# Modulated transformer block with differential attention, latent attention and gated feed-forward

A Trainium2 kernel in Tile, and a series of changes to it. Each change is traced through the code, then its result is given.

The kernel runs one transformer block over 1024 rows: modulation columns from `ada`, normalised and transposed input `hT`, projections, two kinds of attention, `w_out`, and a gated feed-forward built from block products. Most fp32 matmul operands are split into a high and a low part, and `mm3` sums three matmuls per product in PSUM. Weights pass through `Stream` objects, whose `pump`, `need`, `allow` and `ahead` decide where in the code each load and each split is emitted. Nearly all large SBUF tiles share tag `s` with `NBUF` = 49 slots, while PSUM has `ND` = 2 double-bank tiles of tag `d` and four one-bank tiles of tag `b`. Most spills and the section results are postponed by `defer` and released by `tick`, and tile dependencies order the engines.

## The inputs

The reference program's inputs, by name, type and shape:

~~~text
x: float32 [1, 1024, 1024]
c: float32 [1, 1024]
w_ada: float32 [1, 1024, 6144]
b_ada: float32 [1, 6144]
g_mix: float32 [1, 1024]
w_in: float32 [1, 1024, 2240]
lambda_q1: float32 [1, 64]
lambda_k1: float32 [1, 64]
lambda_q2: float32 [1, 64]
lambda_k2: float32 [1, 64]
g_diff_out: float32 [1, 128]
g_q_lat: float32 [1, 384]
w_q_up: float32 [1, 384, 768]
g_kv_lat: float32 [1, 256]
w_kv_up: float32 [1, 256, 1024]
w_out: float32 [1, 1024, 1024]
g_ffn: float32 [1, 1024]
w_ffn_gate: float32 [1, 1024, 2816]
w_ffn_up: float32 [1, 1024, 2816]
w_ffn_down: float32 [1, 2816, 1024]
g_final: float32 [1024]
~~~

## The kernel

This version passes the check below. Parts that the changes do not touch are left out, as marked.

~~~python
from contextlib import ExitStack
import numpy as np
import concourse.bass as bass
import concourse.tile as tile
from concourse import mybir
F32 = mybir.dt.float32
F32R = mybir.dt.float32r
AF = mybir.ActivationFunctionType
ALU = mybir.AluOpType
P = 128
S = 1024
D = 1024
KT = 8
NF = 22
EPS = 1e-6
SLOPES = [0.25, 0.0625, 0.015625, 0.00390625]
MLA_SCALE = 192 ** -0.5
NBUF = 49
LT = 4
PD = 1
DSP = 2
ALLOW = [(6, 'rope'), (15, ('qup', 2)), (25, ('kvup', 1)), (34, None)]
SPILL = 'gpsimd'
DS = 4
ND = 2
LA = 5
PUMP = (2, 2)
LC = 1
KEEP = [(n, (0, b)) for n in ("qn", "kn", "qp") for b in range(2)]
LEAD = 2
COMB = lambda h, i: i < 5 or i%2
ND0 = 3
WOE = [('vector', 'gpsimd', None), ('vector', 'gpsimd', None), ('vector', 'gpsimd', None), ('vector', 'gpsimd', None), ('gpsimd', 'vector', None), ('gpsimd', 'vector', None), ('gpsimd', 'vector', None), ('gpsimd', 'vector', None)]
WOL = {-9: 0, -8: 1, -7: 2, -3: 3, 2: 5, 4: 7}
WOD = {1: [0], 3: [1], 5: [2]}
AL = {6: 0, 7: 2}
FILL0 = (1, 1, 1, 1)
LEAD2 = 4
GSP = 'gpsimd'
AHEAD = 4
DN = 4
LV = 2
NFILL = 20
GQ = 18
GK = 3
LA0 = 2
QRE = 'gpsimd'
ORD0 = [(1, 1), (0, 1), (0, 2), (1, 2), (0, 2), (0, 0), (0, 0), (0, 0), (1, 0), (1, 0), (1, 0), (1, 0)]
IT0 = (0, 4, 1, 2, 3, 5, 6, 7)
NLATE = 1
class Stream:
    def __init__(self, ahead):
        self.items = []
        self.index = {}
        self.d = 0
        self.p = 0
        self.ahead = ahead
        self.end = 0
    def allow(self, name=None):
        self.end = len(self.items) if name is None else self.index[name] + 1
    def add(self, name, dma, prep):
        self.index[name] = len(self.items)
        self.items.append((dma, prep))
    def load(self, n=1):
        for _ in range(n):
            if self.d < len(self.items):
                self.items[self.d][0]()
                self.d += 1
    def pump(self, n=1):
        for _ in range(n):
            if self.p >= self.end:
                return
            while self.d <= self.p:
                self.load()
            self.items[self.p][1]()
            self.p += 1
            while self.d < min(self.p + self.ahead, self.end):
                self.load()
    def need(self, name):
        self.end = max(self.end, self.index[name] + 1)
        while self.p <= self.index[name]:
            self.pump()
def emit(ctx, tc, a, out, dbg=None, rec=None):
    nc = rec or tc.nc
    con = ctx.enter_context(tc.tile_pool(name="con", bufs=1))
    sp = ctx.enter_context(tc.tile_pool(name="sp", bufs=1))
    sm = ctx.enter_context(tc.tile_pool(name="sm", bufs=1))
    pp = ctx.enter_context(tc.tile_pool(name="pp", bufs=1, space=bass.MemoryType.PSUM))
    dr = ctx.enter_context(tc.tile_pool(name="dr", bufs=1, space=bass.MemoryType.DRAM))
    cnt = [0]
    def nm(s):
        cnt[0] += 1
        return f"{s}_{cnt[0]}"
    def slot(shape, dt, name):
        n = nm(name)
        if rec:
            rec.alloc(n)
        return sp.tile([P] + list(shape), dt, name=n, tag="s", bufs=NBUF)
    def psd():
        return pp.tile([P, 2, 512], F32, name=nm("psd"), tag="d", bufs=ND)
    def psb():
        return pp.tile([P, 512], F32, name=nm("psb"), tag="b", bufs=8 - 2 * ND)
    def small(w, name, bufs=6):
        return sm.tile([P, w], F32, name=nm(name), tag=name, bufs=bufs)
    def f(ap):
        return ap.bitcast(F32)
# ... lines 107 to 111 left out
    def defer(n, fn):
        deferred.append([n, fn])
    def tick():
        for e in deferred:
            e[0] -= 1
        ready = [e for e in deferred if e[0] <= 0]
        deferred[:] = [e for e in deferred if e[0] > 0]
        for e in ready:
            e[1]()
    def flush():
        while deferred:
            tick()
    def sub(eng, o, x, y):
        eng.tensor_tensor(out=o, in0=x, in1=y, op=ALU.subtract)
    def split(raw, hi, lo, eng=None, heng=None):
        if heng is None:
            nc.scalar.copy(hi, raw)
        else:
            heng.tensor_copy(hi, raw)
        sub(eng or nc.vector, lo, raw, f(hi))
    vecs = slot([1024], F32, "vecs")
    ld(out=vecs[:78, 0:128], in_=a["vecs"])
    ident = con.tile([P, P], F32, name="ident")
    ld(out=ident, in_=a["ident"])
    ones = con.tile([P, P], F32, name="ones")
    nc.vector.memset(ones, 1.0)
    mhalf = con.tile([P, 8], F32, name="mhalf")
    nc.vector.memset(mhalf, -0.5)
    warm = con.tile([P, 1], F32, name="warm")
    nc.scalar.activation(warm, ones[:, 0:1], AF.Silu)
    V = con.tile([P, 78], F32, name="V")
    V1 = con.tile([P, 48], F32, name="V1")
    cact = con.tile([P, 8], F32, name="cact")
    acol = con.tile([P, 2, 8], F32, name="acol")
    fcol = con.tile([P, 2, 8], F32, name="fcol")
    g08 = con.tile([P, 1], F32, name="g08")
    rsd = con.tile([P, 4, 8], F32, name="rsd")
    rs1 = con.tile([P, 4, 8], F32, name="rs1")
    neglam = con.tile([P, 1], F32, name="neglam")
    xr = {}
    def load_x(t):
        xr[t] = slot([1024], F32, "x")
        ld(out=xr[t], in_=a["x"][t * P:(t + 1) * P, :])
    tmp = psb()
    nc.tensor.transpose(tmp[:, 0:78], vecs[:78, 0:128], ident[:78, :78])
    nc.vector.tensor_copy(V, tmp[:, 0:78])
    nc.vector.tensor_scalar(out=V1, in0=V[:, 8:56], scalar1=1.0, scalar2=None, op0=ALU.add)
    nc.vector.tensor_scalar(out=g08, in0=V[:, 77:78], scalar1=0.8, scalar2=None, op0=ALU.mult)
    nc.scalar.activation(cact, V[:, 0:8], AF.Silu)
    def bcol(sec, j):
        return V[:, 8 + 8 * sec + j:9 + 8 * sec + j]
    def b1col(sec, j):
        return V1[:, 8 * sec + j:8 * sec + j + 1]
    def rstd_of(ss, n, w=1, out_=None):
        r = out_ if out_ is not None else small(w, "rstd")
        nc.gpsimd.tensor_scalar(out=r, in0=ss, scalar1=1.0 / n, scalar2=EPS, op0=ALU.mult, op1=ALU.add)
        nc.gpsimd.tensor_tensor(out=r, in0=r, in1=mhalf[:, 0:w], op=ALU.pow)
        return r
    adar = {}
    W = {}
    def load_ada(k):
        adar[k] = [slot([4, 256], F32, "ada") for _ in range(2)]
        for q in range(2):
            ld(out=adar[k][q], in_=a["ada_a"][k, :, q * 4:(q + 1) * 4, :])
    def ada_cols(k):
        acc = slot([2, 256], F32, "acc")
        for kt in range(8):
            src = adar[k][kt // 4][:, kt % 4, :]
            c = cact[:, kt:kt + 1]
            if kt < 2:
                nc.vector.tensor_scalar(out=acc[:, kt, :], in0=src, scalar1=c, scalar2=None, op0=ALU.mult)
            else:
                nc.vector.scalar_tensor_tensor(out=acc[:, kt % 2, :], in0=src, scalar=c, in1=acc[:, kt % 2, :],
                                               op0=ALU.mult, op1=ALU.add)
        nc.vector.tensor_tensor(out=acc[:, 0, :], in0=acc[:, 0, :], in1=acc[:, 1, :], op=ALU.add)
        ps = psb()
        for s in range(2):
            mm(ps[:, s:s + 1], lhsT=acc[:, 0, s * 128:(s + 1) * 128], rhs=ones[:, 0:1], start=True, stop=True)
        nc.vector.scalar_tensor_tensor(out=acol[:, 0, k:k + 1], in0=ps[:, 0:1], scalar=b1col(1, k),
                                       in1=V[:, 56 + k:57 + k], op0=ALU.add, op1=ALU.mult)
        nc.vector.tensor_tensor(out=acol[:, 1, k:k + 1], in0=ps[:, 1:2], in1=bcol(0, k), op=ALU.add)
        del adar[k]
    raws = {}
    def witem(st, name, src, shape, eng=None, split_=None, view=None):
        def dma():
            raws[name] = slot(shape, F32, "raw")
            ld(out=raws[name], in_=src)
        def prep():
            hi = slot(shape, F32R, "whi")
            lo = slot(shape, F32R, "wlo")
            split(raws[name], hi, lo, eng)
            W[name] = (hi, lo)
            del raws[name]
        st.add(name, dma, prep)
    load_ada(0)
    for t in range(4):
        load_x(t)
    st = Stream(3)
    win = a["w_in"]
    for k in range(8):
        st.add(("ada", k), (lambda k=k: load_ada(k)) if k else (lambda: None), lambda k=k: ada_cols(k))
        witem(st, ("s0", k), win[k * P:(k + 1) * P, 0:1024], [1024], nc.gpsimd)
    for t in range(4, 8):
        st.add(("x", t), lambda t=t: load_x(t), lambda t=t: x_norm(t))
    accs = {}
    def ada_items(sec, done):
        for kt in range(8):
            def dma(kt=kt):
                raws[("ad", sec, kt)] = slot([1024], F32, "adr")
                ld(out=raws[("ad", sec, kt)], in_=a["w_ada"][kt * P:(kt + 1) * P, sec * 1024:(sec + 1) * 1024])
            def prep(kt=kt):
                src = raws.pop(("ad", sec, kt))
                c = cact[:, kt:kt + 1]
                if kt == 0:
                    accs[sec] = slot([1024], F32, "acc")
                    nc.vector.tensor_scalar(out=accs[sec], in0=src, scalar1=c, scalar2=None, op0=ALU.mult)
                else:
                    nc.vector.scalar_tensor_tensor(out=accs[sec], in0=src, scalar=c, in1=accs[sec],
                                                   op0=ALU.mult, op1=ALU.add)
                if kt == 7:
                    acc = accs.pop(sec)
                    defer(3, lambda: done(acc))
            st.add(("ad", sec, kt), dma, prep)
    gbc = {}
    def row_bc(sec):
        def dma():
            raws[("gb", sec)] = slot([1024], F32, "gbr")
            ld(out=raws[("gb", sec)], in_=a["b_ada"][0:1, sec * 1024:(sec + 1) * 1024].to_broadcast([P, 1024]))
        st.add(("gb", sec), dma, lambda: None)
        def done(acc):
            g = slot([1024], F32, "gbc")
            br = raws.pop(("gb", sec))
            for n in range(2):
                ps = psb()
                pin(mm(ps, lhsT=ones, rhs=acc[:, n * 512:(n + 1) * 512], start=True, stop=True))
                nc.vector.tensor_tensor(out=g[:, n * 512:(n + 1) * 512], in0=ps, in1=br[:, n * 512:(n + 1) * 512], op=ALU.add)
            gbc[sec] = g
        ada_items(sec, done)
    def col_sec(sec, fin):
        def done(acc):
            ps = psb()
            for j in range(8):
                pin(mm(ps[:, j:j + 1], lhsT=acc[:, j * 128:(j + 1) * 128], rhs=ones[:, 0:1], start=True, stop=True))
            fin(ps)
        ada_items(sec, done)
    def fin_scf(ps):
        nc.vector.tensor_tensor(out=fcol[:, 0, :], in0=ps[:, 0:8], in1=V1[:, 32:40], op=ALU.add)
        nc.vector.tensor_tensor(out=fcol[:, 0, :], in0=fcol[:, 0, :], in1=V[:, 64:72], op=ALU.mult)
    def fin_shf(ps):
        nc.vector.tensor_tensor(out=fcol[:, 1, :], in0=ps[:, 0:8], in1=V[:, 32:40], op=ALU.add)
    row_bc(2)
    col_sec(4, fin_scf)
    for q in range(4):
        witem(st, ("dv", q), win[q * 256:(q + 1) * 256, 1024:1536].rearrange("(k p) n -> p k n", p=P), [2, 512], nc.gpsimd)
    for q in range(4):
        witem(st, ("lq", q), win[q * 256:(q + 1) * 256, 1536:1920].rearrange("(k p) n -> p k n", p=P), [2, 384])
    col_sec(3, fin_shf)
    row_bc(5)
    def load_tabs():
        raws["rope"] = slot([8, 2, 64], F32, "rope")
        ld(out=raws["rope"], in_=a["rope"])
    for q in range(3):
        n = 3 if q < 2 else 2
        witem(st, ("lk", q), win[q * 384:q * 384 + n * 128, 1920:2240].rearrange("(k p) n -> p k n", p=P), [n, 320])
    st.add("rope", load_tabs, lambda: None)
    for k in range(3):
        witem(st, ("qup", k), a["w_q_up"][k * P:(k + 1) * P, :], [768], nc.gpsimd)
    for k in range(2):
        witem(st, ("kvup", k), a["w_kv_up"][k * P:(k + 1) * P, :], [1024], nc.gpsimd)
    def x_norm(t):
        junk = slot([1024], F32, "junk")
        ss = small(1, "ss")
        nc.scalar.activation(junk, xr[t], AF.Square, accum_out=ss)
        r = rstd_of(ss, D)
        nc.vector.tensor_scalar(out=xr[t], in0=xr[t], scalar1=r, scalar2=None, op0=ALU.mult)
    hT = {}
    def make_h(hf, k):
        ps = psb()
        for t in range(4):
            nc.tensor.transpose(ps[:, t * 128:(t + 1) * 128], xr[hf * 4 + t][:, k * 128:(k + 1) * 128], ident)
        if k % 2 == 0:
            hT[hf, k // 2] = (slot([2, 512], F32R, "hh"), slot([2, 512], F32R, "hl"))
        hi, lo = (z[:, k % 2, :] for z in hT[hf, k // 2])
        tmp = slot([512], F32, "ht")
        nc.scalar.activation(tmp, ps, AF.Identity, scale=acol[:, 0, k:k + 1], bias=acol[:, 1, k:k + 1])
        split(tmp, hi, lo)
    def h_op(hf, k):
        hi, lo = hT[hf, k // 2]
        return hi[:, k % 2, :], lo[:, k % 2, :]
    def mm3(o, A, B, start, stop):
        (ah, al), (bh, bl) = A, B
        mm(o, lhsT=ah, rhs=bh, start=start, stop=False)
        mm(o, lhsT=ah, rhs=bl, start=False, stop=False)
        mm(o, lhsT=al, rhs=bh, start=False, stop=stop)
    scr = {}
    def scratch(name, shape):
        scr[name] = dr.tile(shape, F32, name="scr_" + name)
    scratch("q", [4, 2, P, 2, 512])
    scratch("k", [4, 2, P, 2, 512])
    scratch("dv", [4, 2, P, 2, 4, 128])
    scratch("mv", [4, 2, P, 2, 4, 128])
    scratch("qn", [4, 2, P, 2, 512])
    scratch("kn", [4, 2, P, 2, 512])
    scratch("qp", [2, 2, P, 2, 512])
    def evac(ps, scale, hi, lo):
        if scale == 1.0:
            nc.scalar.copy(hi, ps)
            sub(nc.vector, lo, ps, f(hi))
        else:
            nc.scalar.activation(hi, ps, AF.Copy, scale=scale)
            nc.vector.scalar_tensor_tensor(out=lo, in0=ps, scalar=scale, in1=f(hi), op0=ALU.mult, op1=ALU.subtract)
    def evac_qk(ps, m, hf):
        E = slot([2, 512], F32R, "E")
        h = m % 4
        evac(ps, -0.125 / SLOPES[h] if m < 4 else 1.0, E[:, 0, :], E[:, 1, :])
        def spill():
            q = scr["q" if m < 4 else "k"][h, hf].rearrange("(l r) m t -> l m r t", l=2)
            for l in range(2):
                sd(out=q[l], in_=f(E[:, l, :]))
        defer(DS, spill)
    st.need(("ada", 0))
    for t in range(4):
        x_norm(t)
    st.load(6)
    def g1(hf):
        d = [psd() for _ in range(2)]
        tgt = [d[m // 2][:, m % 2, :] for m in range(4)] + [psb(), psb()]
        def prep(k):
            if hf == 0:
                st.need(("s0", k))
            make_h(hf, k)
        prep(0)
        prep(1)
        for k in range(8):
            w = W["s0", k]
            for m in range(6):
                mm3(tgt[m], [z[:, m * 128:(m + 1) * 128] for z in w], h_op(hf, k), k == 0, k == 7)
            if k + 2 < 8:
                prep(k + 2)
            if hf or k >= 6:
                st.pump(2)
        last = []
        for m in range(6, 8):
            d2 = psb()
            last.append(d2)
            for k in range(8):
                mm3(d2, [z[:, m * 128:(m + 1) * 128] for z in W["s0", k]], h_op(hf, k), k == 0, k == 7)
            for e in range(3):
                evac_qk(tgt[(m - 6) * 3 + e], (m - 6) * 3 + e, hf)
                tick()
                st.pump(1)
        for m in range(6, 8):
            evac_qk(last[m - 6], m, hf)
            tick()
    st.ahead = 5
    st.allow(("ad", 2, 3))
    g1(0)
    st.need(("x", 7))
    st.ahead = 4
    st.allow(("dv", 3))
    g1(1)
    st.need(("dv", 3))
    st.allow(("ad", 5, 7))
    vt = {}
    def evac_v(ps, name, t):
        if t % 2 == 0:
            vt[name] = (slot([2, 512], F32R, "vh"), slot([2, 512], F32R, "vl"))
        hi, lo = vt[name]
        evac(ps, 1.0, hi[:, t % 2, :], lo[:, t % 2, :])
        if t % 2 == 0:
            return
        def spill():
            for l, z in ((0, hi), (1, lo)):
                for tt in range(2):
                    u = t - 1 + tt
                    sd(out=scr[name][:, u // 4, :, l, u % 4, :].rearrange("h p d -> p h d"),
                       in_=f(z[:, tt, :]).rearrange("p (h d) -> p h d", h=4))
        defer(DS, spill)
    ql = {}
    kvl = {}
    KB = {}
    lat = {}
    def lat_q(t):
        d = psb()
        for k in range(8):
            A = [z[:, (t % 4) * 128:(t % 4 + 1) * 128] for z in h_op(t // 4, k)]
            mm3(d[:, 0:384], A, [z[:, k % 2, :] for z in W["lq", k // 2]], k == 0, k == 7)
        n = slot([384], F32, "latq")
        ss = small(1, "ssq")
        nc.scalar.activation(n, d[:, 0:384], AF.Square, accum_out=ss)
        nc.scalar.activation(n, d[:, 0:384], AF.Copy, scale=rstd_of(ss, 384))
        lat["q", t] = n
    def lat_k(t):
        d = psb()
        for k in range(8):
            A = [z[:, (t % 4) * 128:(t % 4 + 1) * 128] for z in h_op(t // 4, k)]
            mm3(d[:, 0:320], A, [z[:, k % 3, :] for z in W["lk", k // 3]], k == 0, k == 7)
        n = slot([640], F32, "latk")
        ss = small(1, "ssk")
        nc.scalar.activation(n[:, 0:256], d[:, 0:256], AF.Square, accum_out=ss)
        rk = rstd_of(ss, 256)
        cs = raws["rope"][:, t, 0, :]
        sn = raws["rope"][:, t, 1, :]
        x = n[:, 512:576]
        nc.scalar.copy(x, d[:, 256:320])
        e = nc.gpsimd
        e.tensor_tensor(out=n[:, 384:448], in0=x, in1=cs, op=ALU.mult)
        e.tensor_tensor(out=n[:, 448:480], in0=x[:, 32:64], in1=sn[:, 0:32], op=ALU.mult)
        e.tensor_tensor(out=n[:, 480:512], in0=x[:, 0:32], in1=sn[:, 32:64], op=ALU.mult)
        for u in range(2):
            e.tensor_tensor(out=n[:, 256 + 64 * u:320 + 64 * u], in0=n[:, 384:448], in1=n[:, 448:512], op=ALU.add)
        nc.vector.tensor_scalar(out=n[:, 0:256], in0=d[:, 0:256], scalar1=rk, scalar2=None, op0=ALU.mult)
        lat["k", t] = n
    def lat_T(kind, hf):
        dst, n, col = (ql, 3, 72) if kind == "q" else (kvl, 2, 75)
        pair = None
        for c in range(3):
            ps = psb()
# ... lines 430 to 447 left out
    def evac_E(ps, scale, name, idx):
        E = slot([2, 512], F32R, "E")
        evac(ps, scale, E[:, 0, :], E[:, 1, :])
        if (name, idx) in KEEP:
            op[(name,) + idx] = E
        else:
            defer(DS, lambda: sd(out=scr[name][idx], in_=f(E)))
    def up_feat(hf, h, name):
        d = psb()
        if name == "qn":
            n, c0, src, key = 3, h * 192, ql, "qup"
        else:
            n, c0, src, key = 2, h * 256, kvl, "kvup"
        for k in range(n):
            mm3(d, [z[:, c0:c0 + 128] for z in W[key, k]], src[hf, k], k == 0, k == n - 1)
        evac_E(d, -1.0 if name == "qn" else 1.0, name, (h, hf))
        tick()
    qr = {}
    def up_qpe(hf):
        for tt in range(4):
# ... lines 468 to 470 left out
            for k in range(3):
                A = [z[:, tt * 128:(tt + 1) * 128] for z in ql[hf, k]]
                B = [z.rearrange("p (h c) -> p h c", c=192)[:, :, 128:192] for z in W["qup", k]]
# ... lines 474 to 489 left out
    def up_qpe_T(hf):
        for hp in range(2):
            E = slot([2, 512], F32R, "qp")
# ... lines 493 to 505 left out
    def up_v(hf, tt):
        d = psb()
        for k in range(2):
            A = [z[:, tt * 128:(tt + 1) * 128] for z in kvl[hf, k]]
            B = [z.rearrange("p (h c) -> p h c", c=256)[:, :, 128:256] for z in W["kvup", k]]
            mm3(d, A, B, k == 0, k == 1)
        evac_v(d, "mv", hf * 4 + tt)
        tick()
    tabs = con.tile([P, 2, 1024], F32, name="tabs")
# ... lines 515 to 525 left out
    st2 = Stream(2)
    def row_item(key, src, sec, eng=nc.gpsimd, leng=None, heng=None):
        def dma():
            raws[key] = slot([1024], F32, "raw")
            ld(out=raws[key], in_=src)
        def prep():
            r = raws.pop(key)
            hi = slot([1024], F32R, "dhi")
            lo = slot([1024], F32R, "dlo")
            eng.tensor_tensor(out=r, in0=r, in1=gbc[sec], op=ALU.mult)
            split(r, hi, lo, leng, heng)
            W[key] = (hi, lo)
        st2.add(key, dma, prep)
    def down_item(fi):
        row_item(("down", fi), a["w_down"][fi * P:(fi + 1) * P, :], 5)
    def g_item(fi):
        witem(st2, ("g", fi), scr["g"][fi], [1024])
    for k in range(8):
        row_item(("wo", k), a["w_out"][k * P:(k + 1) * P, :], 2, *(e and getattr(nc, e) for e in WOE[k]))
    def ops_items(kind, c):
        key = (kind, c)
        def raw(u):
            def dma():
                raws[key, u] = slot([8, 128], F32, "raw")
                ld(out=raws[key, u], in_=a["w_" + kind][2 * c + u])
            return dma
        def pair(name, src):
            n = src.shape[1]
            hi = slot([n, 128], F32R, "whi")
            lo = slot([n, 128], F32R, "wlo")
            split(src, hi, lo)
            for z in range(n // 4):
                W[name[z], c, kind] = (hi[:, 4 * z:4 * z + 4, :], lo[:, 4 * z:4 * z + 4, :])
        def first():
            pair("12", raws[key, 0])
        def sums():
            r1, r2 = raws[key, 0], raws[key, 1]
            s = slot([8, 128], F32, "ssum")
            t = slot([8, 128], F32, "ssum")
            add = nc.gpsimd.tensor_tensor
            add(out=s[:, 0:4, :], in0=r2[:, 0:4, :], in1=r2[:, 4:8, :], op=ALU.add)
            sub(nc.gpsimd, s[:, 4:8, :], s[:, 0:4, :], r1[:, 0:4, :])
            pair("56", s)
            sub(nc.gpsimd, t[:, 0:4, :], r1[:, 0:4, :], r2[:, 0:4, :])
            sub(nc.gpsimd, t[:, 4:8, :], r1[:, 4:8, :], s[:, 4:8, :])
            raws[key, 2] = t
        def third():
            pair("73", raws.pop((key, 2)))
        def fourth():
            raws.pop((key, 0))
            r = raws.pop((key, 1))
            w = slot([8, 128], F32R, "w4")
            split(r[:, 4:8, :], w[:, 0:4, :], w[:, 4:8, :])
            W["4", c, kind] = (w[:, 0:4, :], w[:, 4:8, :])
        none = lambda: None
        return [(("A",) + key, raw(0), first), (("S",) + key, raw(1), sums), (("T",) + key, none, third),
                (("D",) + key, none, fourth)]
    NP = NF // 2
    KINDS = ("gate", "up")
    scratch("g", [NF, P, 1024])
    for c in range(NP):
        its = [it for kind in KINDS for it in ops_items(kind, c)]
        for z in IT0 if c == 0 else range(8):
            st2.add(*its[z])
    for fi in range(NF):
        down_item(fi)
        g_item(fi)
    def load_t(key, src):
        t = slot([2, 512], F32R, "op")
        if key[0] in "AQ":
            r = src[0:64] if key[0] == "A" else src[64:128]
            for u in range(2):
                ld(out=f(t[u * 64:(u + 1) * 64]), in_=r)
        else:
            ld(out=f(t), in_=src)
        op[key] = t
    def loads_of(kind, h, hf):
        r = []
        if kind == "D":
            r.append(lambda: load_t(("A", h, hf), scr["q"][h, hf]))
            for b in range(hf + 1):
                r.append(lambda b=b: load_t(("K", h, b), scr["k"][h, b]))
            r.insert(1, lambda: load_t(("Q", h, hf), scr["q"][h, hf]))
            for b in range(hf + 1):
                r.append(lambda b=b: load_t(("DV", h, b), scr["dv"][h, b].rearrange("p l t d -> p l (t d)")))
        else:
            if h % 2 == 0 and ("qp", (h // 2, hf)) not in KEEP:
                r.append(lambda: load_t(("qp", h // 2, hf), scr["qp"][h // 2, hf]))
            for n in ("qn", "kn"):
                if (n, (h, hf)) not in KEEP:
                    r.append(lambda n=n: load_t((n, h, hf), scr[n][h, hf]))
            r.append(lambda: load_t(("MV", h, hf), scr["mv"][h, hf].rearrange("p l t d -> p l (t d)")))
        return r
    MG = {}
    su = {}
    PT = {}
    def softmax_in(n, src, L, tab, scale, st_, m):
        s, nb, rs = st_["s"][m], st_["nb"], st_["rs"]
        nc.vector.tensor_tensor_reduce(out=s, in0=src, in1=tab, op0=ALU.add, op1=ALU.min, scale=scale, scalar=3.0e38,
                                       accum_out=nb[:, m:m + 1])
        nc.scalar.activation(s, s, AF.Exp, bias=nb[:, m:m + 1], scale=-1.0, accum_out=rs[:, m:m + 1])
    def score_parts(n, unit):
        kind, h, i = unit
        L = 128 * (i + 1)
# ... lines 630 to 633 left out
        if kind == "D":
# ... lines 635 to 638 left out
            else:
                e["s"] = [slot([1024], F32, "s")[:, :L] for _ in range(2)]
            def part(m):
                dd = d if L <= 512 else psd()
                for b in range(hq + 1):
                    w = min(512, L - 512 * b)
                    o = dd[:, m if L <= 512 else b, :w]
                    k = op["K", h, b][:, m, :w]
                    mm(o, lhsT=op["A", h, hq][:, m, qo:qo + 128], rhs=k, start=True, stop=False)
                    mm(o, lhsT=op["Q", h, hq][:, m, qo:qo + 128], rhs=k, start=False, stop=True)
                src = d[:, m, :L] if L <= 512 else dd.rearrange("p a b -> p (a b)")[:, :L]
                softmax_in(n, src, L, tabs[:, 0, 896 - 128 * i:1024], SLOPES[h], e, m)
            return [lambda: part(0), lambda: part(1)]
        e["s"] = [slot([1024], F32, "s")[:, :L]]
        def part():
            dd = psd() if hq else psb()
            for b in range(hq + 1):
# ... lines 656 to 667 left out
    def mid(n, unit):
        e = su[n]
        kind, h, i = unit
        nc.vector.reciprocal(e["rr"], e["rs"])
        if kind == "D":
            nc.vector.tensor_scalar(out=e["nb"][:, 0:1], in0=e["rs"][:, 0:1], scalar1=e["rr"][:, 1:2], scalar2=neglam,
                                    op0=ALU.mult, op1=ALU.mult)
            nc.gpsimd.tensor_copy(rs1[:, h, i:i + 1], e["rr"][:, 0:1])
        else:
            nc.gpsimd.tensor_scalar(out=e["s"][0], in0=e["s"][0], scalar1=e["rr"][:, 0:1], scalar2=1.0,
                                    op0=ALU.mult, op1=ALU.mult)
    def comb(n, unit):
        e = su[n]
        if unit[0] == "D":
            if COMB(unit[1], unit[2]):
                nc.vector.scalar_tensor_tensor(out=e["s"][0], in0=e["s"][1], scalar=e["nb"][:, 0:1], in1=e["s"][0],
                                               op0=ALU.mult, op1=ALU.add)
            else:
                nc.gpsimd.tensor_scalar(out=e["s"][1], in0=e["s"][1], scalar1=e["nb"][:, 0:1], scalar2=1.0, op0=ALU.mult,
                                        op1=ALU.mult)
                nc.gpsimd.tensor_tensor(out=e["s"][0], in0=e["s"][0], in1=e["s"][1], op=ALU.add)
    def t_parts(n, unit):
# ... lines 690 to 692 left out
        for g in range(i // 4 + 1):
            def part(g=g):
                kbs = list(range(4 * g, min(4 * g + 4, i + 1)))
                nk = len(kbs)
# ... lines 697 to 750 left out
    def grp(kind, h, hf):
        return [(kind, h, 4 * hf + i) for i in range(4)]
    def zipped(x, y):
        r = []
        for i in range(max(len(x), len(y))):
            r += x[i:i + 1] + y[i:i + 1]
        return r
# ... lines 758 to 775 left out
    NU = len(units)
    NS = NU + LT + 2
# ... lines 778 to 784 left out
    def step(n, LA):
        k = 0
        while loads and (loads[0][0] <= n or (k < 2 and loads[0][0] <= n + LA)):
            loads.pop(0)[1]()
            k += 1
        sc = score_parts(n, units[n]) if n < NU else []
        tp = t_parts(n - LT, units[n - LT]) if LT <= n < NU + LT else []
        for z in range(2):
            if z < len(tp):
                tp[z]()
            if z == 0 and 1 <= n < NU + 1:
                mid(n - 1, units[n - 1])
            if z < len(sc):
                sc[z]()
        if LC <= n < NU + LC:
            comb(n - LC, units[n - LC])
        if LT + 1 <= n < NU + LT + 1:
            kind, h, i = units[n - LT - 1]
            if i % 2 == 1:
                pv(kind, h, i // 2)
            su.pop(n - LT - 1)
        tick()
# ... lines 807 to 809 left out
    def heads(o, hds, n, t):
        hf, c0 = t // 4, (t % 4) * 128
        for z, hd in enumerate(hds):
            L_ = [MG[hd, hf][:, l, c0:c0 + 128] for l in range(2)]
            mm3(o, L_, [y[:, n * 512:(n + 1) * 512] for y in W["wo", hd]], z == 0, z == len(hds) - 1)
    def wout_d(t):
        r = x1[t] = slot([1024], F32, "x1")
        ld(out=r, in_=a["x"][t * P:(t + 1) * P, :])
        for hd in range(4):
            for n in range(2):
                o = psb()
                heads(o, [hd], n, t)
                rn = r[:, n * 512:(n + 1) * 512]
                nc.vector.scalar_tensor_tensor(out=rn, in0=o, scalar=rsd[:, hd, t:t + 1], in1=rn, op0=ALU.mult, op1=ALU.add)
    done = 0
    for t in range(8):
        d = psb()
        for k in range(8):
            A = [z[:, (t % 4) * 128:(t % 4 + 1) * 128] for z in h_op(t // 4, k)]
# ... lines 829 to 839 left out
    for t in range(8):
        fill.append((3.2, lambda t=t: (st.need(("lk", 2)), st.need("rope"), lat_k(t))))
        if t == 0:
            fill.append((1.3, lambda: lat_T("q", 1)))
        if t == 4:
            fill.append((1.3, lambda: lat_T("k", 0)))
    for hf in range(2):
        fill.append((4.0, lambda hf=hf: (st.need(("qup", 2)), up_qpe(hf))))
        for h in range(4):
            fill.append((1.95, lambda hf=hf, h=h: up_feat(hf, h, "qn")))
        fill.append((1.7, lambda hf=hf: up_qpe_T(hf)))
        if hf == 0:
            fill.append((1.3, lambda: lat_T("k", 1)))
    nq = len(fill)
    for hf in range(2):
        for h in range(4):
            fill.append((1.3, lambda hf=hf, h=h: (st.need(("kvup", 1)), up_feat(hf, h, "kn"))))
        for tt in range(4):
            fill.append((1.3, lambda hf=hf, tt=tt: up_v(hf, tt)))
    tq = sum(x[0] for x in fill[:nq])
    tk = sum(x[0] for x in fill[nq:])
    at = 0.0
    n0 = done
    for z, (cost, fn) in enumerate(fill):
        fn()
        for q, name in ALLOW:
            if z == q:
                st.allow(name)
        st.pump(PUMP[0] if z < nq else PUMP[1])
        tick()
        at += cost
        goal = n0 + (GQ - n0) * at / tq if at < tq else GQ + GK * (at - tq) / tk
        while done < min(NFILL, int(goal)):
            step(done, LA0)
            done += 1
    while st.p < st.end:
        st.pump()
    W.clear()
    for n in range(done, NS):
        step(n, LA)
        if n - NU in WOL:
            st2.need(("wo", WOL[n - NU]))
        for t in WOD.get(n - NU, []):
            wout_d(t)
    flush()
    st2.need(("wo", 7))
    def wout_m(t):
        r = x1[t]
        d = psd()
        for n in range(2):
            heads(d[:, n, :], range(4, 8), n, t)
        nc.vector.tensor_tensor(out=r, in0=d.rearrange("p a b -> p (a b)"), in1=r, op=ALU.add)
    scratch("x1", [8, P, 1024])
    def norm2(t):
        n = xn[t] = slot([1024], F32, "xn")
        ss = small(1, "ss")
        nc.scalar.activation(n, x1[t], AF.Square, accum_out=ss)
        nc.vector.tensor_scalar(out=n, in0=x1[t], scalar1=rstd_of(ss, D), scalar2=None, op0=ALU.mult)
        sd(out=scr["x1"][t], in_=x1.pop(t))
    A = {}
    sa = {}
    def act(h, z, jp):
        s = sa[h, z, jp] = slot([2, 512], F32, "ht")
        for j in range(2):
            k = 4 * z + 2 * jp + j
            ps = psb()
            for t in range(4):
                nc.tensor.transpose(ps[:, t * 128:(t + 1) * 128], xn[h * 4 + t][:, k * 128:(k + 1) * 128], ident)
            nc.scalar.activation(s[:, j, :], ps, AF.Identity, scale=fcol[:, 0, k:k + 1], bias=fcol[:, 1, k:k + 1])
    def aop(n, jp, src):
        hi, lo = A[n, jp] = (slot([2, 512], F32R, "ah"), slot([2, 512], F32R, "al"))
        split(src, hi, lo)
    def half0(z, jp):
        act(0, z, jp)
        aop("12"[z], jp, sa[0, z, jp])
    def half1(jp):
        act(1, 0, jp)
        act(1, 1, jp)
        a11, a21, a12, a22 = sa[0, 0, jp], sa[0, 1, jp], sa[1, 0, jp], sa[1, 1, jp]
        t2 = slot([2, 512], F32, "ta")
        sa["t2", jp] = t2
        sub(nc.vector, a11, a12, a11)
        sub(nc.vector, t2, a22, a11)
        aop("6", jp, t2)
        sub(nc.gpsimd, a12, a22, a12)
        sub(nc.gpsimd, a21, a21, t2)
        aop("5", jp, a11)
    def rest(n, jp):
        aop(n, jp, sa[{"7": (1, 0), "3": (1, 1), "4": (0, 1)}[n] + (jp,)])
    def ahead(name, lead=LEAD):
        z = min(st2.index[name] + lead, len(st2.items) - 1)
        st2.ahead = AHEAD
        st2.end = max(st2.end, min(z + 1 + AHEAD, len(st2.items)))
        while st2.p <= z:
            st2.pump()
    fill = [lambda z=z, jp=jp: half0(z, jp) for z in range(2) for jp in range(2)]
    def more(n):
        for _ in range(n):
            if fill:
                fill.pop(0)()
# ... lines 940 to 954 left out
    def product(n, c, kind):
        o = psb()
        for k in range(4):
            mm3(o, [z[:, k, :] for z in W[n, c, kind]], [z[:, k % 2, :] for z in A[n, k // 2]], k == 0, k == 3)
        del W[n, c, kind]
        return o
    def gu(c, kind, res):
# ... lines 962 to 964 left out
        C = [slot([2, 512], F32, "cf") for _ in range(2)]
        res[kind] = C
        def prod(item, n):
            ahead((item, kind, c))
            return product(n, c, kind)
        def add(o, x, y):
            nc.vector.tensor_tensor(out=o, in0=x, in1=y, op=ALU.add)
        def fin(x, y, f_, t):
            o = C[f_][:, t, :]
            add(o, x, y)
            if up:
                g = res["gate"][f_][:, t, :]
                nc.gpsimd.tensor_tensor(out=g, in0=g, in1=o, op=ALU.mult)
                if (f_, t) in ((1, 0), (0, 1)):
                    getattr(nc, GSP).dma_start(out=scr["g"][2 * c + f_], in_=res["gate"][f_].rearrange("p a b -> p (a b)"))
            else:
                nc.scalar.activation(o, o, AF.Silu)
# ... lines 982 to 998 left out
    def down(fs, t, last):
        c0 = t * 128
        L_ = [[g[:, c0:c0 + 128] for g in W["g", fi]] for fi in fs]
        r = x1[t]
        if not last or t < 7:
# ... lines 1004 to 1013 left out
            rs = rstd_of(ss, D)
            def scale():
                nc.vector.scalar_tensor_tensor(out=o, in0=r, scalar=rs, in1=gbc["fin"], op0=ALU.mult, op1=ALU.mult)
                ld(out=out[t * P:(t + 1) * P, :], in_=o)
            late.append(scale)
            if t < 7 - NLATE:
                late.pop(0)()
            return
        o = slot([1024], F32, "o")
        ss = small(2, "rs")
        for n in range(2):
            d = psb()
            c = slice(n * 512, (n + 1) * 512)
            for z, fi in enumerate(fs):
# ... lines 1028 to 1030 left out
            if n == 0:
                nc.gpsimd.tensor_tensor(out=r[:, c], in0=r[:, c], in1=gbc["fin"][:, c], op=ALU.mult)
        for fn in late:
            fn()
        nc.vector.tensor_tensor(out=ss[:, 0:1], in0=ss[:, 0:1], in1=ss[:, 1:2], op=ALU.add)
        rs = rstd_of(ss[:, 0:1], D)
        nc.scalar.activation(o[:, 0:512], r[:, 0:512], AF.Copy, scale=rs)
        nc.vector.scalar_tensor_tensor(out=o[:, 512:], in0=r[:, 512:], scalar=rs, in1=gbc["fin"][:, 512:], op0=ALU.mult,
                                       op1=ALU.mult)
        for n in range(2):
            c = slice(n * 512, (n + 1) * 512)
            (ld if n else ld)(out=out[t * P:(t + 1) * P, c], in_=o[:, c])
    order = ORD0
    for c in range(NP):
        res = {}
        gen = [gu(c, kind, res) for kind in KINDS]
        for w, m in order if c == 0 else [(0, 0)] * 6 + [(1, 0)] * 6:
            next(gen[w])
            more(m)
    A.clear()
    gbc["fin"] = slot([1024], F32, "gfin")
    ld(out=gbc["fin"], in_=a["g_final"].to_broadcast([P, 1024]))
    ahead(("g", 1), 2)
    for t in range(8):
        x1[t] = slot([1024], F32, "x1")
        ld(out=x1[t], in_=scr["x1"][t])
    for c in range(NP):
        for t in range(8):
            ahead(("g", 2 * c + 1), min(t, LEAD2))
# ... lines 1060 to 1062 left out
_INS = ["x", "vecs", "ident", "ada_a", "w_ada", "b_ada", "w_in", "rope", "w_q_up", "w_kv_up", "tabs", "lam", "w_out",
        "w_gate", "w_up", "w_down", "g_final"]
def layout(inputs):
# ... lines 1066 to 1072 left out
    wa = g["w_ada"][0]
    sec = wa.reshape(8, 128, 6, 8, 128)
    r["ada_a"] = np.stack([sec[:, :, 1], sec[:, :, 0]], 3).transpose(2, 1, 0, 3, 4).reshape(8, 128, 8, 256)
    r["w_ada"] = wa
    r["b_ada"] = g["b_ada"]
    r["w_in"] = g["w_in"][0]
    inv = np.float32(10000.0) ** (-np.arange(0, 64, 2, dtype=np.float32) / np.float32(64))
    ang = np.arange(S, dtype=np.float32)[:, None] * inv[None]
    cos, sin = np.cos(ang), np.sin(ang)
    tab = np.stack([np.concatenate([cos, cos], 1), np.concatenate([-sin, sin], 1)], 1).astype(np.float32)
    r["rope"] = tab.reshape(8, 128, 2, 64).transpose(1, 0, 2, 3)
    r["w_q_up"] = g["w_q_up"][0]
    r["w_kv_up"] = g["w_kv_up"][0]
    rel = np.arange(P)[:, None] + 896 - np.arange(S)[None, :]
    r["tabs"] = np.stack([np.where(rel >= 0, rel, 1.0e30), np.where(rel >= 0, 0.0, 1.0e30)], 1).astype(np.float32)
    r["lam"] = np.concatenate([g["lambda_q1"], g["lambda_k1"], g["lambda_q2"], g["lambda_k2"]], 1)
# ... lines 1089 to 1094 left out
def kernel(**inputs):
# ... lines 1096 to 1099 left out
    for n, v in layout(inputs).items():
        arrays[f"in_{n}_dram"] = v
        a[n] = nc.dram_tensor(f"in_{n}_dram", v.shape, mybir.dt.from_np(v.dtype), kind="ExternalInput").ap()
    out = nc.dram_tensor("out_0_dram", (S, D), F32, kind="ExternalOutput").ap()
# ... lines 1104 to 1108 left out
~~~

## The check

Each version is built for the chip and then run in the instruction-level simulator with its race detector on. The run must end, and the outputs must be finite and agree with the reference within bounds. A version can fail by a data race (a PSUM bank conflict among them), a semaphore race, a deadlock, NaN or inf, wrong values, a read of memory that it has not written, or a refusal by the build. The simulator fills memory that was never written with NaN and refuses most reads of bytes that still belong to an earlier tile. Tile gives a tile its slot at its first write; tiles of one tag take their slots in the order in which the code first writes them, while other ready work may be reordered; a deadlock over slots is found when the kernel is built.

## Change 1, to the kernel above

~~~diff
--- before.py
+++ after.py
@@ -368,10 +368,10 @@
     g1(0)
     st.need(("x", 7))
     st.ahead = 4
-    st.allow(("dv", 3))
+    st.allow(("lq", 3))
     g1(1)
     st.need(("dv", 3))
-    st.allow(("ad", 5, 7))
+    st.allow(("ad", 2, 7))
     vt = {}
     def evac_v(ps, name, t):
         if t % 2 == 0:
@@ -384,7 +384,7 @@
             for l, z in ((0, hi), (1, lo)):
                 for tt in range(2):
                     u = t - 1 + tt
-                    sd(out=scr[name][:, u // 4, :, l, u % 4, :].rearrange("h p d -> p h d"),
+                    (nc.scalar.dma_start if name == "dv" else sd)(out=scr[name][:, u // 4, :, l, u % 4, :].rearrange("h p d -> p h d"),
                        in_=f(z[:, tt, :]).rearrange("p (h d) -> p h d", h=4))
         defer(DS, spill)
     ql = {}
~~~

The change lets `st` run through `("lq", 3)` during `g1(1)`, sets the later limit to `("ad", 2, 7)`, and issues the `dv` spills from the scalar queue. Two things are to be checked: whether the `lq` slots taken during `g1(1)` fit the `NBUF` slots without a circular wait, and whether every `st` item is still prepared before its first reader under the new `st.end`.

`("dv", 3)` has index 40 in `st` and `("lq", 3)` 44. `p` enters `g1(1)` at 25, and the sixteen pumps of its k loop bring it to 41; with `st.ahead = 4` all four `lq` raws are loaded. That loop has no `tick()`, so the `done` of sections 2 and 4 stay deferred. Held are `s0` 16, `hT` 16, `dv` 8, two `acc`, one `gbr` and four raws: 47, even with every `xr` and `E` tile released. `("lq", 0)` leaves 48, the `hi` of `("lq", 1)` makes 49, and its `lo` needs a fiftieth.

That raw is freed only by writing this `lo`. Section 2's `done`, at the third tick, would free `acc` and `gbr`, but its `g` comes after `lo` in tag order. Of four `psb` buffers, `tgt[4]`, `tgt[5]` and `last[0]` hold three, awaiting later `E` tiles; the first `ps` holds the fourth, awaiting `g`. The second `ps`, and the m = 7 matmuls reading every `s0`, get none. The circle is closed.

The item order holds: `st.need(("lk", 2))`, index 64, prepares everything before it.

Verdict: it deadlocks.

Result: the version deadlocked.

~~~text
DeadlockException: Deadlock detected!
Tile psb_202_1049 (needed by I-1050, InstMatmult from kernel.py::246) is waiting for a slot of tag 'b' of pool 'pp' (bufs=4); all of that tag's slots are held by psb_137_702, psb_138_703, psb_192_997, psb_201_1046.
[cut]
~~~

## Change 2, to the kernel above

This one passes the check and is taken as given; later changes start from it.

~~~diff
--- before.py
+++ after.py
@@ -19,12 +19,12 @@
 LT = 4
 PD = 1
 DSP = 2
-ALLOW = [(6, 'rope'), (15, ('qup', 2)), (25, ('kvup', 1)), (34, None)]
+ALLOW = [(0, 'rope'), (12, ('qup', 2)), (25, None)]
 SPILL = 'gpsimd'
 DS = 4
 ND = 2
 LA = 5
-PUMP = (2, 2)
+PUMP = (1, 1)
 LC = 1
 KEEP = [(n, (0, b)) for n in ("qn", "kn", "qp") for b in range(2)]
 LEAD = 2
@@ -210,11 +210,12 @@
     win = a["w_in"]
     for k in range(8):
         st.add(("ada", k), (lambda k=k: load_ada(k)) if k else (lambda: None), lambda k=k: ada_cols(k))
-        witem(st, ("s0", k), win[k * P:(k + 1) * P, 0:1024], [1024], nc.gpsimd)
+        witem(st, ("s0", k), win[k * P:(k + 1) * P, 0:1024], [1024], nc.gpsimd if k else nc.vector)
     for t in range(4, 8):
         st.add(("x", t), lambda t=t: load_x(t), lambda t=t: x_norm(t))
     accs = {}
     def ada_items(sec, done):
+        its = []
         for kt in range(8):
             def dma(kt=kt):
                 raws[("ad", sec, kt)] = slot([1024], F32, "adr")
@@ -231,13 +232,13 @@
                 if kt == 7:
                     acc = accs.pop(sec)
                     defer(3, lambda: done(acc))
-            st.add(("ad", sec, kt), dma, prep)
+            its.append((("ad", sec, kt), dma, prep))
+        return its
     gbc = {}
     def row_bc(sec):
         def dma():
             raws[("gb", sec)] = slot([1024], F32, "gbr")
             ld(out=raws[("gb", sec)], in_=a["b_ada"][0:1, sec * 1024:(sec + 1) * 1024].to_broadcast([P, 1024]))
-        st.add(("gb", sec), dma, lambda: None)
         def done(acc):
             g = slot([1024], F32, "gbc")
             br = raws.pop(("gb", sec))
@@ -246,30 +247,31 @@
                 pin(mm(ps, lhsT=ones, rhs=acc[:, n * 512:(n + 1) * 512], start=True, stop=True))
                 nc.vector.tensor_tensor(out=g[:, n * 512:(n + 1) * 512], in0=ps, in1=br[:, n * 512:(n + 1) * 512], op=ALU.add)
             gbc[sec] = g
-        ada_items(sec, done)
+        its = ada_items(sec, done)
+        return its[:6] + [(("gb", sec), dma, lambda: None)] + its[6:]
     def col_sec(sec, fin):
         def done(acc):
             ps = psb()
             for j in range(8):
                 pin(mm(ps[:, j:j + 1], lhsT=acc[:, j * 128:(j + 1) * 128], rhs=ones[:, 0:1], start=True, stop=True))
             fin(ps)
-        ada_items(sec, done)
+        return ada_items(sec, done)
     def fin_scf(ps):
         nc.vector.tensor_tensor(out=fcol[:, 0, :], in0=ps[:, 0:8], in1=V1[:, 32:40], op=ALU.add)
         nc.vector.tensor_tensor(out=fcol[:, 0, :], in0=fcol[:, 0, :], in1=V[:, 64:72], op=ALU.mult)
     def fin_shf(ps):
         nc.vector.tensor_tensor(out=fcol[:, 1, :], in0=ps[:, 0:8], in1=V[:, 32:40], op=ALU.add)
-    row_bc(2)
-    col_sec(4, fin_scf)
-    for q in range(4):
-        witem(st, ("dv", q), win[q * 256:(q + 1) * 256, 1024:1536].rearrange("(k p) n -> p k n", p=P), [2, 512], nc.gpsimd)
-    for q in range(4):
-        witem(st, ("lq", q), win[q * 256:(q + 1) * 256, 1536:1920].rearrange("(k p) n -> p k n", p=P), [2, 384])
-    col_sec(3, fin_shf)
-    row_bc(5)
     def load_tabs():
         raws["rope"] = slot([8, 2, 64], F32, "rope")
         ld(out=raws["rope"], in_=a["rope"])
+    for it in row_bc(2):
+        st.add(*it)
+    for q in range(4):
+        witem(st, ("dv", q), win[q * 256:(q + 1) * 256, 1024:1536].rearrange("(k p) n -> p k n", p=P), [2, 512], nc.gpsimd)
+    for it in col_sec(4, fin_scf):
+        st.add(*it)
+    for q in range(4):
+        witem(st, ("lq", q), win[q * 256:(q + 1) * 256, 1536:1920].rearrange("(k p) n -> p k n", p=P), [2, 384])
     for q in range(3):
         n = 3 if q < 2 else 2
         witem(st, ("lk", q), win[q * 384:q * 384 + n * 128, 1920:2240].rearrange("(k p) n -> p k n", p=P), [n, 320])
@@ -278,6 +280,9 @@
         witem(st, ("qup", k), a["w_q_up"][k * P:(k + 1) * P, :], [768], nc.gpsimd)
     for k in range(2):
         witem(st, ("kvup", k), a["w_kv_up"][k * P:(k + 1) * P, :], [1024], nc.gpsimd)
+    st3 = Stream(2)
+    for it in col_sec(3, fin_shf):
+        st3.add(*it)
     def x_norm(t):
         junk = slot([1024], F32, "junk")
         ss = small(1, "ss")
@@ -292,9 +297,8 @@
         if k % 2 == 0:
             hT[hf, k // 2] = (slot([2, 512], F32R, "hh"), slot([2, 512], F32R, "hl"))
         hi, lo = (z[:, k % 2, :] for z in hT[hf, k // 2])
-        tmp = slot([512], F32, "ht")
-        nc.scalar.activation(tmp, ps, AF.Identity, scale=acol[:, 0, k:k + 1], bias=acol[:, 1, k:k + 1])
-        split(tmp, hi, lo)
+        nc.scalar.activation(ps, ps, AF.Identity, scale=acol[:, 0, k:k + 1], bias=acol[:, 1, k:k + 1])
+        split(ps, hi, lo)
     def h_op(hf, k):
         hi, lo = hT[hf, k // 2]
         return hi[:, k % 2, :], lo[:, k % 2, :]
@@ -327,7 +331,7 @@
         def spill():
             q = scr["q" if m < 4 else "k"][h, hf].rearrange("(l r) m t -> l m r t", l=2)
             for l in range(2):
-                sd(out=q[l], in_=f(E[:, l, :]))
+                nc.scalar.dma_start(out=q[l], in_=f(E[:, l, :]))
         defer(DS, spill)
     st.need(("ada", 0))
     for t in range(4):
@@ -371,7 +375,7 @@
     st.allow(("dv", 3))
     g1(1)
     st.need(("dv", 3))
-    st.allow(("ad", 5, 7))
+    st.allow(("lk", 2))
     vt = {}
     def evac_v(ps, name, t):
         if t % 2 == 0:
@@ -384,7 +388,7 @@
             for l, z in ((0, hi), (1, lo)):
                 for tt in range(2):
                     u = t - 1 + tt
-                    sd(out=scr[name][:, u // 4, :, l, u % 4, :].rearrange("h p d -> p h d"),
+                    (nc.scalar.dma_start if name == "dv" else sd)(out=scr[name][:, u // 4, :, l, u % 4, :].rearrange("h p d -> p h d"),
                        in_=f(z[:, tt, :]).rearrange("p (h d) -> p h d", h=4))
         defer(DS, spill)
     ql = {}
@@ -583,10 +587,15 @@
     NP = NF // 2
     KINDS = ("gate", "up")
     scratch("g", [NF, P, 1024])
+    late_ada = row_bc(5)
     for c in range(NP):
         its = [it for kind in KINDS for it in ops_items(kind, c)]
         for z in IT0 if c == 0 else range(8):
             st2.add(*its[z])
+        if c >= 1:
+            for _ in range(2):
+                if late_ada:
+                    st2.add(*late_ada.pop(0))
     for fi in range(NF):
         down_item(fi)
         g_item(fi)
@@ -877,6 +886,9 @@
     W.clear()
     for n in range(done, NS):
         step(n, LA)
+        if n > done:
+            st3.allow()
+            st3.pump()
         if n - NU in WOL:
             st2.need(("wo", WOL[n - NU]))
         for t in WOD.get(n - NU, []):
@@ -1047,6 +1059,7 @@
         for w, m in order if c == 0 else [(0, 0)] * 6 + [(1, 0)] * 6:
             next(gen[w])
             more(m)
+            tick()
     A.clear()
     gbc["fin"] = slot([1024], F32, "gfin")
     ld(out=gbc["fin"], in_=a["g_final"].to_broadcast([P, 1024]))
~~~

## Change 3, on top of change 2

~~~diff
--- before.py
+++ after.py
@@ -174,19 +174,20 @@
         for q in range(2):
             ld(out=adar[k][q], in_=a["ada_a"][k, :, q * 4:(q + 1) * 4, :])
     def ada_cols(k):
-        acc = slot([2, 256], F32, "acc")
+        ps = psb()
+        part = [ps[:, 0:256], ps[:, 256:512]]
+        acc = slot([256], F32, "acc")
         for kt in range(8):
             src = adar[k][kt // 4][:, kt % 4, :]
             c = cact[:, kt:kt + 1]
             if kt < 2:
-                nc.vector.tensor_scalar(out=acc[:, kt, :], in0=src, scalar1=c, scalar2=None, op0=ALU.mult)
+                nc.vector.tensor_scalar(out=part[kt], in0=src, scalar1=c, scalar2=None, op0=ALU.mult)
             else:
-                nc.vector.scalar_tensor_tensor(out=acc[:, kt % 2, :], in0=src, scalar=c, in1=acc[:, kt % 2, :],
+                nc.vector.scalar_tensor_tensor(out=acc if kt == 7 else part[kt % 2], in0=src, scalar=c, in1=part[kt % 2],
                                                op0=ALU.mult, op1=ALU.add)
-        nc.vector.tensor_tensor(out=acc[:, 0, :], in0=acc[:, 0, :], in1=acc[:, 1, :], op=ALU.add)
-        ps = psb()
+        nc.vector.tensor_tensor(out=acc, in0=acc, in1=part[0], op=ALU.add)
         for s in range(2):
-            mm(ps[:, s:s + 1], lhsT=acc[:, 0, s * 128:(s + 1) * 128], rhs=ones[:, 0:1], start=True, stop=True)
+            mm(ps[:, s:s + 1], lhsT=acc[:, s * 128:(s + 1) * 128], rhs=ones[:, 0:1], start=True, stop=True)
         nc.vector.scalar_tensor_tensor(out=acol[:, 0, k:k + 1], in0=ps[:, 0:1], scalar=b1col(1, k),
                                        in1=V[:, 56 + k:57 + k], op0=ALU.add, op1=ALU.mult)
         nc.vector.tensor_tensor(out=acol[:, 1, k:k + 1], in0=ps[:, 1:2], in1=bcol(0, k), op=ALU.add)
@@ -210,7 +211,7 @@
     win = a["w_in"]
     for k in range(8):
         st.add(("ada", k), (lambda k=k: load_ada(k)) if k else (lambda: None), lambda k=k: ada_cols(k))
-        witem(st, ("s0", k), win[k * P:(k + 1) * P, 0:1024], [1024], nc.gpsimd if k else nc.vector)
+        witem(st, ("s0", k), win[k * P:(k + 1) * P, 0:1024], [1024], nc.gpsimd)
     for t in range(4, 8):
         st.add(("x", t), lambda t=t: load_x(t), lambda t=t: x_norm(t))
     accs = {}
@@ -264,14 +265,12 @@
     def load_tabs():
         raws["rope"] = slot([8, 2, 64], F32, "rope")
         ld(out=raws["rope"], in_=a["rope"])
+    for q in range(4):
+        witem(st, ("dv", q), win[q * 256:(q + 1) * 256, 1024:1536].rearrange("(k p) n -> p k n", p=P), [2, 512], nc.gpsimd)
+    for q in range(4):
+        witem(st, ("lq", q), win[q * 256:(q + 1) * 256, 1536:1920].rearrange("(k p) n -> p k n", p=P), [2, 384])
     for it in row_bc(2):
         st.add(*it)
-    for q in range(4):
-        witem(st, ("dv", q), win[q * 256:(q + 1) * 256, 1024:1536].rearrange("(k p) n -> p k n", p=P), [2, 512], nc.gpsimd)
-    for it in col_sec(4, fin_scf):
-        st.add(*it)
-    for q in range(4):
-        witem(st, ("lq", q), win[q * 256:(q + 1) * 256, 1536:1920].rearrange("(k p) n -> p k n", p=P), [2, 384])
     for q in range(3):
         n = 3 if q < 2 else 2
         witem(st, ("lk", q), win[q * 384:q * 384 + n * 128, 1920:2240].rearrange("(k p) n -> p k n", p=P), [n, 320])
~~~

The change accumulates `ada_cols` in a `psb` tile, returns the first `s0` split to gpsimd, and rewrites the `st` list so that `dv` and `lq` precede `row_bc(2)`. Two things are to be checked: whether the items that `st.allow(("ad", 2, 3))` admits during `g1(0)` fit the `NBUF` slots, and whether `fcol[:, 0, :]` is written before `act` reads it.

`("dv", 0)` now has index 20, `("lq", 0)` 24 and `("ad", 2, 3)` 31, so `end` is 32 in `g1(0)`. `p` is 20 after k = 7; six pumps prepare four `dv` and two `lq` items, and `st.ahead = 5` leaves two `lq` raws and three `adr` loaded. `st.allow(("dv", 3))` sets `end` to 24, below `p` = 26, so every pump in `g1(1)` returns at once. Held are `s0` 16, `hT` of half 0 8, `dv` 8, `lq` 4, raws 2, `adr` 3 and `xr` 4: 45, with every `E` spilled. Two `hT` pairs make 49, and `make_h(1, 4)` needs a fiftieth for `hh`.

The preps that free raws and `adr` first write tiles later in tag order. `xr` waits for the k = 7 transposes, but `tgt[4]`, `tgt[5]` and the `ps` of k = 4 and 5, both bound for the missing pair, hold all four `psb` buffers. `s0` waits for m = 6 and 7, behind these. Nothing moves.

Second fault: the diff deletes the loop over `col_sec(4, fin_scf)`, which fed `fcol[:, 0, :]`. The slot deadlock, found at the build, comes before any read in `act`.

Verdict: it deadlocks.

Result: the version deadlocked.

~~~text
DeadlockException: Deadlock detected!
Tile hh_157_822 (needed by I-825, InstTensorCopy from kernel.py::128) is waiting for a slot of tag 's' of pool 'sp' (bufs=49); all of that tag's slots are held by adr_133_689, adr_137_700, adr_141_711, hh_149_732, hh_153_768, hh_39_187, hh_57_273, hh_75_377, hh_91_477, hl_150_733, hl_154_769, hl_40_188, hl_58_274, hl_76_378, hl_92_478, raw_124_644, raw_128_653, whi_118_631, whi_122_640, whi_126_649, whi_131_685, whi_135_696, whi_139_707, whi_36_178, whi_44_209, whi_52_260, whi_62_313, whi_70_364, whi_80_417, whi_87_466, whi_96_517, wlo_119_632, wlo_123_641, wlo_127_650, wlo_132_686, wlo_136_69 [cut]
[cut]
~~~

## Change 4, on top of change 2

~~~diff
--- before.py
+++ after.py
@@ -174,19 +174,20 @@
         for q in range(2):
             ld(out=adar[k][q], in_=a["ada_a"][k, :, q * 4:(q + 1) * 4, :])
     def ada_cols(k):
-        acc = slot([2, 256], F32, "acc")
+        ps = psb()
+        part = [ps[:, 0:256], ps[:, 256:512]]
+        acc = slot([256], F32, "acc")
         for kt in range(8):
             src = adar[k][kt // 4][:, kt % 4, :]
             c = cact[:, kt:kt + 1]
             if kt < 2:
-                nc.vector.tensor_scalar(out=acc[:, kt, :], in0=src, scalar1=c, scalar2=None, op0=ALU.mult)
+                nc.vector.tensor_scalar(out=part[kt], in0=src, scalar1=c, scalar2=None, op0=ALU.mult)
             else:
-                nc.vector.scalar_tensor_tensor(out=acc[:, kt % 2, :], in0=src, scalar=c, in1=acc[:, kt % 2, :],
+                nc.vector.scalar_tensor_tensor(out=acc if kt == 7 else part[kt % 2], in0=src, scalar=c, in1=part[kt % 2],
                                                op0=ALU.mult, op1=ALU.add)
-        nc.vector.tensor_tensor(out=acc[:, 0, :], in0=acc[:, 0, :], in1=acc[:, 1, :], op=ALU.add)
-        ps = psb()
+        nc.vector.tensor_tensor(out=acc, in0=acc, in1=part[0], op=ALU.add)
         for s in range(2):
-            mm(ps[:, s:s + 1], lhsT=acc[:, 0, s * 128:(s + 1) * 128], rhs=ones[:, 0:1], start=True, stop=True)
+            mm(ps[:, s:s + 1], lhsT=acc[:, s * 128:(s + 1) * 128], rhs=ones[:, 0:1], start=True, stop=True)
         nc.vector.scalar_tensor_tensor(out=acol[:, 0, k:k + 1], in0=ps[:, 0:1], scalar=b1col(1, k),
                                        in1=V[:, 56 + k:57 + k], op0=ALU.add, op1=ALU.mult)
         nc.vector.tensor_tensor(out=acol[:, 1, k:k + 1], in0=ps[:, 1:2], in1=bcol(0, k), op=ALU.add)
@@ -210,7 +211,7 @@
     win = a["w_in"]
     for k in range(8):
         st.add(("ada", k), (lambda k=k: load_ada(k)) if k else (lambda: None), lambda k=k: ada_cols(k))
-        witem(st, ("s0", k), win[k * P:(k + 1) * P, 0:1024], [1024], nc.gpsimd if k else nc.vector)
+        witem(st, ("s0", k), win[k * P:(k + 1) * P, 0:1024], [1024], nc.gpsimd)
     for t in range(4, 8):
         st.add(("x", t), lambda t=t: load_x(t), lambda t=t: x_norm(t))
     accs = {}
~~~

The change accumulates the `ada_cols` products in two halves of one `psb` tile, keeps the final sum in an SBUF `acc`, and returns the first `s0` split to gpsimd. Two things are to be checked: whether the matmuls write `ps[:, 0:2]` only after the last read of `part[0]`, and whether `ps`, held longer, leaves enough `psb` buffers for `make_h` and `tgt`.

`part[0]` is last read by `nc.vector.tensor_tensor(out=acc, in0=acc, in1=part[0], op=ALU.add)`. Both matmuls take `acc` as `lhsT`, so the dependency on `acc` puts them behind that read. Even `kt` sum in `part[0]`, odd in `part[1]`, and `kt == 7` moves the odd sum into `acc`, so all eight products are counted. The Trainium skill's PSUM page says a group's first matmul clears written-bits, not data, and overwrites its own elements; so with `start=True` old sums add nothing and column 0 survives the second matmul.

Tag `b` has `8 - 2 * ND` = 4 buffers. In `g1(0)` `tgt[4]` and `tgt[5]` keep two; the `ps` of `ada_cols(k)` and of `make_h(0, k)` rotate through the others, each emptied by readers that need no later `psb`. `ps` also waits for the slot of `acc`: at `ada_cols(7)` live are `s0` 14, `hT` 8, `xr` 4, `ada` 2, one raw and three early `x`, so `acc` is the 33rd of 49. `prep(7)` precedes `last`, and the gpsimd split touches only SBUF.

Verdict: it passes the check.

Result: the version passed the check.
